# A change to a kernel

A Trainium2 kernel in raw Bass. Each change is traced through the code before it is run; then its result is given, and at the end why.

## The inputs

From the reference program:

~~~python
D_MODEL = 1024
BATCH = 1
SEQ = 256
DEPTH = 2
GRID_W = 64
CTX_LEN = 256
N_EVEN = (DEPTH + 1) // 2
N_ODD = DEPTH // 2
MLSTM_HEADS = 4
MLSTM_DQK = 64
MLSTM_DV = 128
MLSTM_CHUNK = 64
HGRN_HEADS = 4
HGRN_DK = 128
HGRN_DV = 128
HGRN_CHUNK = 32
HYENA_WIDTH = 512
HYENA_GROUPS = 8
HYENA_ORDER = 2
HYENA_EMB = 33
HYENA_FILTER_HIDDEN = 64
HYENA_SHORT = 3
HYENA_TARGET = 1e-2
HYENA_FAST_PCT = 0.3
HYENA_SLOW_PCT = 1.5
RET_HEADS = 4
RET_DQK = 128
RET_DV = 128
RET_CHUNK = 64
ROPE_BASE = 10000.0
N_EXPERTS = 64
TOP_K = 8
EXPERT_HIDDEN = 256
SHARED_HIDDEN = 256
ROUTED_SCALE = 2.5
MOE_BLOCK = 128
DEEPNORM_ALPHA = (2 * DEPTH) ** 0.25
DEEPNORM_BETA = (8 * DEPTH) ** -0.25
EPS = 1e-5
NEG_BIG = -1e30
MLSTM_SPLITS = (MLSTM_HEADS * MLSTM_DQK, MLSTM_HEADS * MLSTM_DQK, MLSTM_HEADS * MLSTM_DV, MLSTM_HEADS * MLSTM_DV, 4 * MLSTM_HEADS)
HGRN_SPLITS = (HGRN_HEADS * HGRN_DK, HGRN_HEADS * HGRN_DV, HGRN_HEADS * HGRN_DK, HGRN_HEADS * HGRN_DK, HGRN_HEADS * HGRN_DV)
~~~

The reference program's inputs, by name, type and shape:

~~~text
x: float32 [1, 256, 1024]
c: float32 [1, 1024]
ctx: float32 [1, 256, 1024]
c_ctx: float32 [1024]
ada_w: float32 [2, 1024, 6144]
ada_b: float32 [2, 6144]
ln_w: float32 [2, 2, 1024]
ln_b: float32 [2, 2, 1024]
even_w_in: float32 [1, 1024, 4112]
mlstm_gate_b: float32 [1, 4, 4]
mlstm_norm_w: float32 [1, 512]
hgrn_lb: float32 [1, 512]
hgrn_norm_w: float32 [1, 512]
even_w_out: float32 [1, 1024, 1024]
odd_w_in: float32 [1, 1024, 3584]
hy_conv_w: float32 [1, 3, 1536]
hy_conv_b: float32 [1, 1536]
hy_f_w1: float32 [1, 33, 64]
hy_f_b1: float32 [1, 64]
hy_f_w2: float32 [1, 64, 64]
hy_f_b2: float32 [1, 64]
hy_f_w3: float32 [1, 64, 64]
hy_f_b3: float32 [1, 64]
hy_f_freq: float32 [1, 64]
hy_f_wout: float32 [1, 64, 2048]
hy_skip: float32 [1, 2, 512]
hy_norm_w: float32 [1, 512]
ret_log_decay: float32 [1, 2, 4]
ret_norm_w: float32 [1, 512]
odd_w_out: float32 [1, 1024, 1024]
router_w: float32 [2, 1024, 64]
router_bias: float32 [2, 64]
exp_w1: float32 [2, 64, 1024, 256]
exp_w3: float32 [2, 64, 1024, 256]
exp_w2: float32 [2, 64, 256, 1024]
sh_w1: float32 [2, 1024, 256]
sh_w3: float32 [2, 1024, 256]
sh_w2: float32 [2, 256, 1024]
~~~

## The kernel

This version passes the check below. Parts that the changes do not touch are left out, as marked.

~~~python
import math
from contextlib import ExitStack
import numpy as np
import concourse.bass as bass
from concourse import mybir
P = 128
D = 1024
KT = D // P
T = 512
NT = T // P
CTX = 256
LAT = 256
TW = 512
HEADS = 4
CHUNK = 32
NCH = T // CHUNK
# ... lines 17 to 50 left out
def shape_tables():
# ... lines 52 to 55 left out
    same = (i[:, None] // CHUNK) == (i[None, :] // CHUNK)
    chunk_of = (i[:, None] // CHUNK == np.arange(P // CHUNK)[None, :]).astype(np.float32)
    iota = np.broadcast_to(np.arange(P, dtype=np.float32), (P, P))
# ... lines 59 to 61 left out
    base = np.concatenate([ident, upper, lower, upper * same, lower * same, chunk_of, iota,
# ... lines 63 to 109 left out
def new_sem(g, name):
    g.n_sems += 1
    sem = g.nc.alloc_semaphore(f"{name}_{g.n_sems}")
    g.sems.append(sem)
    return sem
# ... lines 115 to 133 left out
def load_stage(g):
# ... lines 135 to 139 left out
    with nc.Block() as block:
        @block.sync
        def _(sp):
            for dst, src in loads:
                sp.dma_start(dst, src).then_inc(loaded, 16)
        @block.gpsimd
        def _(pool):
            pool.memset(g.zero_row[:], 0.0).then_inc(zeroed, 1)
            pool.memset(g.ada_rows[:], 0.0).then_inc(zeroed, 1)
            pool.wait_ge(zeroed, 2)
        @block.scalar
        def _(act):
            act.wait_ge(loaded, 16 * len(loads))
            nc.scalar.activation(g.c_act[:], g.c_cols[:], ACT.Silu).then_inc(act_done, 1)
            act.wait_ge(act_done, 1)
class AdaRows:
    PIECES, PER_GROUP = 12, 4
# ... lines 157 to 161 left out
    def load_piece(self, eng, n):
        if n >= self.slots:
            eng.wait_ge(self.used, n - self.slots + 1)
        src = self.g.dram["ada_w"][self.l, n // self.PER_GROUP, n % self.PER_GROUP]
        eng.dma_start(self.ring[:, n % self.slots], src).then_inc(self.loaded[n % self.slots], 16)
# ... lines 167 to 171 left out
        bank = self.g.bank[self.banks[group % 2]]
# ... lines 173 to 204 left out
            def _(sp):
                rows.load(sp)
            @block.tensor
            def _(pe):
                for n in range(rows.PIECES):
                    rows.multiply(pe, n)
            @block.scalar
            def _(act):
                for group in range(3):
                    rows.copy(act, group)
def ada_columns_stage(g, l):
    nc = g.nc
    bias_loaded, turned, added = (new_sem(g, n) for n in ("ada_b_loaded", "ada_turned", "ada_added"))
    with ExitStack() as ctx:
        bias = ctx.enter_context(nc.sbuf_tensor(f"ada_bias{l}", [P, MODS * KT], F32))
        with nc.Block() as block:
            @block.sync
            def _(sp):
                sp.dma_start(bias[:], g.dram["ada_b"][l]).then_inc(bias_loaded, 16)
            @block.tensor
            def _(pe):
                for group in range(3):
                    for c in range(4):
                        last = nc.tensor.transpose(g.bank[group][:, c * P:(c + 1) * P], g.ada_rows[:, group, c * P:(c + 1) * P], g.ident)
                    last.then_inc(turned, 1)
            @block.vector
            def _(dve):
                link = Chain(dve, added)
                dve.wait_ge(bias_loaded, 16)
                mods = g.mods[:, l]
                for group in range(3):
                    dve.wait_ge(turned, group + 1)
                    part = slice(group * 16, group * 16 + 16)
                    src = g.bank[group][:].rearrange("p (c j x) -> p j c x", c=4, x=32)[:, :, :, 0:2]
                    link(nc.vector.tensor_tensor(mods[:, part].rearrange("p (j c) v -> p j c v", j=4), src,
                                                 bias[:, part].rearrange("p (j c) -> p j c", j=4).unsqueeze(3).broadcast_to([P, 4, 4, 2]), ALU.add))
# ... lines 241 to 243 left out
def modulate_stage(g, l, shift, scale, tiles, rows, prefetch):
# ... lines 245 to 247 left out
    turned, modulated, row_ready, row_copied = (new_sem(g, x) for x in ("turned", "modulated", "row_ready", "row_copied"))
    mods = g.mods[:, l]
    with nc.Block() as block:
        @block.sync
        def _(sp):
            prefetch.start(sp)
        @block.tensor
        def _(pe):
            for k in range(KT):
                if k >= 4:
                    pe.wait_ge(modulated, len(streams) * (k - 3))
                for i in tiles:
                    last = nc.tensor.transpose(g.bank[k % 4][:, i * P:(i + 1) * P], g.h[:, i, k * P:(k + 1) * P], g.ident)
                last.then_inc(turned, 1)
            for v in range(2):
                for k in range(KT):
                    col = mods[:, rows * KT + k, v:v + 1].broadcast_to([P, P])
                    last = nc.tensor.matmul(g.bank[4 + 2 * v + k // 4][:, (k % 4) * P:(k % 4 + 1) * P], col, g.ident,
                                            start=True, stop=True)
            last.then_inc(row_ready, 1)
        @block.scalar
        def _(act):
            for k in range(KT):
                act.wait_ge(turned, k + 1)
                for v, a, b in streams:
                    nc.scalar.activation(g.xt[:, k, a:b], g.bank[k % 4][:, a:b], ACT.Identity,
                                         bias=mods[:, shift * KT + k, v:v + 1],
                                         scale=mods[:, scale * KT + k, v:v + 1]).then_inc(modulated, 1)
        @block.vector
        def _(dve):
            dve.wait_ge(row_ready, 1)
            for v in range(2):
                for half in range(2):
                    nc.vector.tensor_copy(g.mod_row[:, v, half * 512:(half + 1) * 512],
                                          g.bank[4 + 2 * v + half][:]).then_inc(row_copied, 1)
# ... lines 283 to 294 left out
        for _ in self.groups[:self.SLOTS]:
            self.load(eng)
def projection_stage(g, weights, jobs, side=None, prefetched=None):
# ... lines 298 to 300 left out
    for gi, (_, kind, tiles, dst, fn) in enumerate(jobs):
        for j in (range(4) if kind == "T" else range(len(tiles))):
            outs.append((gi, kind, tiles, j, dst, fn))
    last_of = {gi: n for n, (gi, *_) in enumerate(outs)}
# ... lines 305 to 309 left out
    silus = [n for n, o in enumerate(outs) if o[-1] == "silu"]
    with ExitStack() as ctx:
# ... lines 312 to 315 left out
        BANKS = 6 if side else 8
        if side:
            side.emptied = emptied
        with nc.Block() as block:
            @block.sync
            def _(sp):
                for gi in range(w_in.next, len(jobs)):
                    if gi >= SLOTS:
                        sp.wait_ge(produced, last_of[gi - SLOTS] + 1)
                    w_in.load(sp)
                if side:
                    side.sync(sp)
            if side:
                @block.gpsimd
                def _(pool):
                    side.load(pool)
            @block.tensor
            def _(pe):
                for n, (gi, kind, tiles, j, dst, fn) in enumerate(outs):
# ... lines 335 to 352 left out
            def _(act):
                for n, (gi, kind, tiles, j, dst, fn) in enumerate(outs):
# ... lines 355 to 357 left out
                    src = g.bank[n % BANKS][:, 0:wd]
                    if fn == "sigmoid":
                        act.wait_ge(produced, n + 1)
                        nc.scalar.activation(dst(j), src, ACT.Sigmoid).then_inc(act_evac, 1)
                    elif fn == "silu":
# ... lines 363 to 366 left out
                        nc.scalar.activation(sig[:, m % 2, 0:wd], src, ACT.Sigmoid).then_inc(squashed, 1)
            @block.vector
            def _(dve):
                for n, (gi, kind, tiles, j, dst, fn) in enumerate(outs):
# ... lines 371 to 373 left out
                    src = g.bank[n % BANKS][:, 0:wd]
                    if fn == "sigmoid":
                        continue
                    if fn == "silu":
                        m = silus.index(n)
                        dve.wait_ge(squashed, m + 1)
                        nc.vector.tensor_tensor(dst(j), src, sig[:, m % 2, 0:wd], ALU.mult).then_inc(dve_evac, 1)
                        continue
                    dve.wait_ge(produced, n + 1)
                    if fn == "heads":
                        src = src.rearrange("p (h d) -> p h d", h=HEADS)
                    if fn == "q_scale" and j < 2:
                        nc.vector.tensor_scalar(dst(j), src, 64.0 ** -0.5, None, ALU.mult).then_inc(dve_evac, 1)
                    else:
                        nc.vector.tensor_copy(dst(j), src).then_inc(dve_evac, 1)
# ... lines 389 to 396 left out
def gates_stage(g, s):
    nc = g.nc
    loaded, made, activated, step, turned = (new_sem(g, x) for x in ("gate_w_loaded", "gates_made", "gate_act", "gate_step", "gate_turned"))
    act_step, moved = new_sem(g, "gate_act_step"), new_sem(g, "gates_moved")
    with ExitStack() as ctx:
# ... lines 402 to 404 left out
        with nc.Block() as block:
            @block.sync
            def _(sp):
                sp.dma_start(wg[:], g.dram["w_gates"]).then_inc(loaded, 16)
                sp.dma_start(gb[:], g.dram["gate_b"]).then_inc(loaded, 16)
            @block.tensor
            def _(pe):
# ... lines 412 to 418 left out
                for d in range(2):
                    for c, src in enumerate((tmp["a"], tmp["m"])):
                        for i in range(NT):
                            at = ((d * 2 + c) * NT + i) * HEADS
                            last = nc.tensor.transpose(g.bank[4][:, at:at + HEADS], src[:, d, i * P:(i + 1) * P],
                                                       g.ident[0:HEADS, 0:HEADS])
                last.then_inc(turned, 1)
            @block.scalar
            def _(act):
                act.wait_ge(made, 1)
                for q in range(4):
                    nc.scalar.activation(tmp["x" if q % 2 else "a"][:, q // 2], g.bank[0][32 * q:32 * q + HEADS, :], ACT.Copy).then_inc(moved, 1)
                act.wait_ge(step, s["n_abs"])
                nc.scalar.activation(tmp["e"][:], tmp["e"][:], ACT.Exp, scale=-1.0).then_inc(act_step, 1)
                act.wait_ge(act_step, 1)
                nc.scalar.activation(tmp["e"][:], tmp["e"][:], ACT.Ln, bias=1.0).then_inc(activated, 1)
                act.wait_ge(turned, 1)
                cols = g.bank[4][:, 0:2 * 2 * NT * HEADS].rearrange("p (d c i) -> p d c i", d=2, c=2)
                nc.scalar.activation(s["a_col"][:], cols[:, :, 0, :], ACT.Copy).then_inc(activated, 1)
                nc.scalar.activation(s["floor_col"][:], cols[:, :, 1, :], ACT.Exp, scale=-1.0).then_inc(activated, 1)
# ... lines 439 to 462 left out
def mlstm_stage(g, s):
    nc = g.nc
    scored, row_max_ready, clamped, exped, weighted, read, summed, step = (
        new_sem(g, x) for x in ("scores_ready", "max_rows_ready", "clamped", "exp_ready", "weights_ready",
                                "scores_used", "values_summed", "dve_step"))
    pool_masked = new_sem(g, "diag_masked")
    units = [(h, d) for h in range(HEADS) for d in range(2)]
    pieces = [(u, j, n, rng) for u, (h, d) in enumerate(units) for j in range(NT)
              for n, rng in enumerate(mlstm_tiles(d, j))]
    tri = {0: g.upper, 1: g.lower}
    with ExitStack() as ctx:
# ... lines 474 to 477 left out
        S = g.bank[0:4]
        ndone = {u: sum(1 for p in pieces if p[0] <= u) for u in range(len(units))}
        ndone[-1] = 0
        with nc.Block() as block:
            @block.sync
            def _(sp):
                sp.dma_start(negsel[:], g.dram["t_negsel"].rearrange("h (a b) -> h a b", a=HEADS)).then_inc(loaded, 16)
            @block.tensor
            def _(pe):
                pe.wait_ge(loaded, 16)
                def scores(u):
# ... lines 489 to 492 left out
                    if d == 0:
                        if u >= 1:
                            pe.wait_ge(weighted, ndone[u - 1])
                        r = slice(64 * (h % 2), 64 * (h % 2) + 64)
                        for j in range(NT):
                            nc.tensor.matmul(S[j][:], s["kT"][r, h // 2, j * P:(j + 1) * P], s["qT"][r, h // 2, :],
                                             start=True, stop=True).then_inc(scored, 1)
# ... lines 500 to 518 left out
            def _(act):
                for n, (u, j, k, (a, b)) in enumerate(pieces):
                    act.wait_ge(clamped, n + 1)
                    w = e[:, u % 2, j, a * P:b * P]
                    nc.scalar.activation(w, w, ACT.Exp).then_inc(exped, 1)
            @block.vector
            def _(dve):
# ... lines 526 to 537 left out
                def weigh(u):
                    h, d = units[u]
                    for n, (uu, j, k, (a, b)) in enumerate(pieces):
# ... lines 541 to 544 left out
                        if k == 0:
                            if d == 0:
                                dve.wait_ge(scored, h * NT + j + 1)
                            link(nc.vector.tensor_tensor(w, w, tri[d], ALU.mult))
                        nc.vector.tensor_tensor(w, w, S[j][:, a * P:b * P], ALU.mult).then_inc(weighted, 1)
                def finish(u):
# ... lines 551 to 561 left out
                    for i in range(NT):
                        src = g.bank[6 + i // 2][:, (i % 2) * 256:(i % 2) * 256 + P]
                        dst = s["y"][:, i, h * P:(h + 1) * P]
                        if d == 0:
                            ins = nc.vector.tensor_scalar(dst, src, inv[:, i:i + 1], None, ALU.mult)
                        else:
                            ins = nc.vector.scalar_tensor_tensor(dst, src, inv[:, i:i + 1], dst, ALU.mult, ALU.add)
# ... lines 569 to 579 left out
def norm_stage(g, y, tiles, groups, center, gate, w_name, mix_base, tag, prefetch=None):
# ... lines 581 to 583 left out
    loaded, step, rooted, turned, copied = (new_sem(g, x) for x in ("norm_w_loaded", "norm_step", "norm_root", "mix_turned", "mix_copied"))
    with ExitStack() as ctx:
# ... lines 586 to 591 left out
        with nc.Block() as block:
            @block.sync
            def _(sp):
                sp.dma_start(w[:], g.dram[w_name]).then_inc(loaded, 16)
                if prefetch:
                    prefetch.start(sp)
            @block.vector
            def _(dve):
                link = Chain(dve, step)
                if center:
                    link(nc.vector.tensor_reduce(st[:, 0], flat, AX.X, ALU.add))
                    link(nc.vector.tensor_scalar(st[:, 0], st[:, 0], 1.0 / width, None, ALU.mult))
                    link(nc.vector.tensor_tensor(flat, flat, st[:, 0].unsqueeze(3).broadcast_to([P, nt, groups, width]), ALU.subtract))
# ... lines 605 to 610 left out
                link(nc.vector.tensor_tensor(flat, flat, st[:, 1].unsqueeze(3).broadcast_to([P, nt, groups, width]), ALU.mult))
                dve.wait_ge(loaded, 16)
                link(nc.vector.tensor_tensor(y, y, w[:].unsqueeze(1).broadcast_to([P, nt, 512]), ALU.mult))
                if gate is not None:
                    link(nc.vector.tensor_tensor(y, y, gate, ALU.mult))
                marks["gated"] = link.n
            @block.scalar
            def _(act):
                act.wait_ge(step, marks["var"])
                nc.scalar.activation(st[:, 1], st[:, 1], ACT.Sqrt).then_inc(rooted, 1)
                for c in range(4):
                    act.wait_ge(turned, c + 1)
                    nc.scalar.activation(g.mix[:, mix_base + c, tiles[0] * P:(tiles[-1] + 1) * P],
                                         g.bank[c][:, 0:nt * P], ACT.Copy).then_inc(copied, 1)
            @block.tensor
            def _(pe):
                pe.wait_ge(step, marks["gated"])
                for c in range(4):
                    for n in range(nt):
                        last = nc.tensor.transpose(g.bank[c][:, n * P:(n + 1) * P], y[:, n, c * P:(c + 1) * P], g.ident)
                    last.then_inc(turned, 1)
def hgrn_stage(g, work, s):
    nc = g.nc
    TILE_CH = P // CHUNK
    SR = 2 * TILE_CH + 1
    (lb_loaded, prep, act_prep, vmasked, zeroed, turned, k1_ready, scored, masked, located, stated, out_ready,
     added) = (new_sem(g, x) for x in (
        "lb_loaded", "hgrn_prep", "hgrn_act", "v_masked", "sc_zeroed", "k1_turned", "k1_ready", "hgrn_scored",
        "hgrn_masked", "s_loc_ready", "state_ready", "hgrn_out_ready", "hgrn_added"))
    lb_step = new_sem(g, "lb_step")
    lb_act = new_sem(g, "lb_act")
    with ExitStack() as ctx:
        sb = lambda n, shape: ctx.enter_context(nc.sbuf_tensor(f"hgrn_{n}", shape, F32))
        lbw = sb("lb", [P, 4, HEADS])
        k, A = (sb(n, [P, HEADS * T]) for n in ("k", "A"))
# ... lines 646 to 652 stand in the diff
        st_more = E.rearrange("p (h s v) -> p h s v", h=HEADS, v=P)
        def state(h, chunk):
            slot = chunk % SR
            return st[:, h, slot] if slot <= TILE_CH else st_more[:, h, slot - TILE_CH - 1]
        def per_chunk(x):
            return x.rearrange("p (c t) -> p c t", t=CHUNK)
        with nc.Block() as block:
            @block.sync
            def _(sp):
                sp.dma_start(lbw[:, 0], g.dram["lb_cols"]).then_inc(lb_loaded, 16)
            @block.scalar
            def _(act):
                act.wait_ge(lb_step, 1)
                nc.scalar.activation(lbw[:, 1], lbw[:, 1], ACT.Exp).then_inc(lb_act, 1)
            @block.vector
            def _(dve):
                link = Chain(dve, lb_step)
                dve.wait_ge(lb_loaded, 16)
                link(nc.vector.tensor_tensor(lbw[:, 1], lbw[:, 0], lbw[:, 0], ALU.subtract))
                dve.wait_ge(lb_act, 1)
                link(nc.vector.reciprocal(lbw[:, 2], lbw[:, 1]))
                link(nc.vector.tensor_tensor(lbw[:, 1], lbw[:, 1], lbw[:, 2], ALU.mult))
                link(nc.vector.tensor_tensor(lbw[:, 2], lbw[:, 1], lbw[:, 1], ALU.subtract))
                link(nc.vector.tensor_scalar(lbw[:, 3], lbw[:, 2], -1.0, 1.0, ALU.mult, ALU.add))
            @block.gpsimd
            def _(pool):
                pool.memset(reset[:], 1.0).then_inc(zeroed, 1)
                pool.wait_ge(zeroed, 1)
                pool.memset(per_chunk(reset[:])[:, :, 0:1], 0.0).then_inc(zeroed, 1)
                pool.memset(sc[:], 0.0).then_inc(zeroed, 1)
                pool.wait_ge(zeroed, 3)
        for d in range(2):
            f = s["f"][d]
            Q2 = f.rearrange("p h t -> p (h t)")
            rev = slice(None, None, -1) if d else slice(None)
            last_t, mid_t = (CHUNK - 1, CHUNK // 2 - 1) if d == 0 else (0, CHUNK // 2)
            tiles = [0, 1, 2, 3] if d == 0 else [1, 0, 3, 2]
            chunk_order = list(range(TILE_CH)) if d == 0 else list(range(TILE_CH))[::-1]
            marks = {}
            ff = f.rearrange("p h t -> p (h t)")
            halves = [slice(0, 2 * T), slice(2 * T, 4 * T)]
            def chunks(half):
                Ac = per_chunk(A[:, half])
                shape = [P, 2 * NCH, CHUNK]
                return Ac, Ac[:, :, mid_t:mid_t + 1].broadcast_to(shape), Ac[:, :, last_t:last_t + 1].broadcast_to(shape)
            prep, act_prep = new_sem(g, "hgrn_prep"), new_sem(g, "hgrn_act")
            with nc.Block() as block:
                @block.vector
                def _(dve):
# ... lines 702 to 709 left out
                    for n, half in enumerate(halves):
                        dve.wait_ge(act_prep, n + 1)
                        for at in range(half.start, half.stop, T):
                            own = slice(at, at + T)
                            link(nc.vector.tensor_tensor_scan(A[:, own][:, rev], reset[:], E[:, own][:, rev], 0.0, ALU.mult, ALU.add))
# ... lines 715 to 717 left out
                    for n, half in enumerate(halves):
                        dve.wait_ge(act_prep, 4 + 2 * n)
                        link(nc.vector.tensor_tensor(Q1[:, half], E[:, half], q[:, half], ALU.mult))
                        marks["Q1", half.start] = link.n
                    for n, half in enumerate(halves):
                        Ac, mid, end = chunks(half)
                        link(nc.vector.tensor_tensor(per_chunk(K1[:, half]), end, Ac, ALU.subtract))
                        marks["K1", half.start] = link.n
                    for n, half in enumerate(halves):
                        dve.wait_ge(act_prep, 7 + 2 * n)
                        link(nc.vector.tensor_tensor(Q2[:, half], E[:, half], q[:, half], ALU.mult))
                    for n, half in enumerate(halves):
                        dve.wait_ge(act_prep, 10)
                        link(nc.vector.tensor_tensor(D1[:, half], D1[:, half], k[:, half], ALU.mult))
                    for n, half in enumerate(halves):
                        dve.wait_ge(act_prep, 11 + n)
                        link(nc.vector.tensor_tensor(K1[:, half], K1[:, half], k[:, half], ALU.mult))
                @block.scalar
                def _(act):
                    for half in halves:
                        act.wait_ge(prep, marks["floor", half.start])
                        nc.scalar.activation(E[:, half], ff[:, half], ACT.Ln).then_inc(act_prep, 1)
                    for half in halves:
                        act.wait_ge(prep, marks["A", half.start])
                        ends = per_chunk(A[:, half])[:, :, last_t]
                        nc.scalar.activation(dend[:, half.start // CHUNK:half.stop // CHUNK], ends, ACT.Exp).then_inc(act_prep, 1)
                        nc.scalar.activation(E[:, half], A[:, half], ACT.Exp).then_inc(act_prep, 1)
                    for n, half in enumerate(halves):
                        act.wait_ge(prep, marks["Q1", half.start])
                        nc.scalar.activation(E[:, half], D1[:, half], ACT.Exp).then_inc(act_prep, 1)
                        act.wait_ge(act_prep, 7 + 2 * n)
                        nc.scalar.activation(D1[:, half], D1[:, half], ACT.Exp, scale=-1.0).then_inc(act_prep, 1)
# ... lines 750 to 757 stand in the diff
            with nc.Block() as block:
                @block.tensor
                def _(pe):
                    def turn_keys(n):
                        i = tiles[n]
                        if n >= 1:
                            pe.wait_ge(k1_ready, n)
                        for h in range(HEADS):
                            at = h * T + i * P
                            last = nc.tensor.transpose(g.bank[0][:, h * P:(h + 1) * P], K1[:, at:at + P], g.ident)
                        last.then_inc(turned, 1)
                        if n >= 1:
                            pe.wait_ge(masked, n * HEADS)
                        for h in range(HEADS):
                            at = h * T + i * P
                            last = nc.tensor.matmul(g.bank[1][:, h * P:(h + 1) * P], D1[:, at:at + P], Q2[:, at:at + P],
# ... lines 774 to 785 stand in the diff
                        if n + 1 < len(tiles):
                            turn_keys(n + 1)
                            locate(n + 1)
                        if n >= 2:
                            pe.wait_ge(added, n - 1)
                        for h in range(HEADS):
                            pe.wait_ge(masked, n * HEADS + h + 1)
                            out = g.bank[6 + n % 2][:, h * P:(h + 1) * P]
                            nc.tensor.matmul(out, sc[:, d, n % 2, h], s["v"][:, i, h * P:(h + 1) * P], start=True, stop=False, skip_group_check=True)
                            for m, c in enumerate(chunk_order):
                                pe.wait_ge(stated, HEADS * (n * TILE_CH + m)) if n or m else pe.wait_ge(state_zeroed, 1)
                                at = h * T + i * P + c * CHUNK
                                last = nc.tensor.matmul(out[c * CHUNK:(c + 1) * CHUNK, :], Q1[:, at:at + CHUNK], state(h, n * TILE_CH + m),
                                                        start=False, stop=m == TILE_CH - 1, skip_group_check=True)
                        last.then_inc(out_ready, 1)
                @block.scalar
                def _(act):
                    for n, i in enumerate(tiles):
                        act.wait_ge(turned, n + 1)
# ... lines 805 to 820 stand in the diff
                    dve.wait_ge(state_zeroed, 1)
                    def add(n):
                        i = tiles[n]
                        dve.wait_ge(out_ready, n + 1)
                        src = g.bank[6 + n % 2][:]
                        if d == 0:
                            nc.vector.tensor_copy(s["y"][:, i], src).then_inc(added, 1)
                        else:
                            nc.vector.tensor_tensor(s["y"][:, i], s["y"][:, i], src, ALU.add).then_inc(added, 1)
                    for n, i in enumerate(tiles):
                        dve.wait_ge(scored, n + 1)
                        for h in range(HEADS):
                            nc.vector.copy_predicated(sc[:, d, n % 2, h], keep.bitcast(U32), g.bank[1][:, h * P:(h + 1) * P]).then_inc(masked, 1)
                        for m, c in enumerate(chunk_order):
                            gc = n * TILE_CH + m
                            for h in range(HEADS):
                                if m == 0:
                                    dve.wait_ge(located, n * HEADS + h + 1)
                                if gc >= 1:
                                    dve.wait_ge(stated, HEADS * (gc - 1) + h + 1)
                                at = h * NCH + i * TILE_CH + c
                                nc.vector.scalar_tensor_tensor(state(h, gc + 1), state(h, gc), dend[:, at:at + 1],
                                                               g.bank[2 + h][:, c * P:(c + 1) * P], ALU.mult, ALU.add).then_inc(stated, 1)
                        if n:
                            add(n - 1)
                    add(len(tiles) - 1)
def residual_stage(g, l, which, tiles, w_out):
    nc = g.nc
    (ln_loaded, produced, step, rooted) = (new_sem(g, x) for x in ("ln_loaded", "y_produced", "ln_step", "ln_root"))
    tag = f"{l}{which}"
    with ExitStack() as ctx:
        ln = ctx.enter_context(nc.sbuf_tensor(f"ln{tag}", [P, 2, D], F32))
        z = ctx.enter_context(nc.sbuf_tensor(f"ln_z{tag}", [P, 2, D], F32))
        stats = ctx.enter_context(nc.sbuf_tensor(f"ln_stats{tag}", [P, 2, 2, 6], F32))
        mv = ctx.enter_context(nc.sbuf_tensor(f"ln_mv{tag}", [P, 4, 4], F32))
        marks = {}
        w = w_out.tile
        with nc.Block() as block:
            @block.sync
            def _(sp):
                sp.dma_start(ln[:], g.dram["ln_rows"][l, which]).then_inc(ln_loaded, 16)
            @block.tensor
            def _(pe):
                pe.wait_ge(w_out.loaded, 16)
                for n, i in enumerate(tiles):
                    for half in range(2):
                        u = 2 * n + half
                        for k in range(KT):
                            last = nc.tensor.matmul(g.bank[u % 8][:], g.mix[:, k, i * P:(i + 1) * P], w[:, k, half * 512:(half + 1) * 512],
                                                    start=k == 0, stop=k == KT - 1)
                        last.then_inc(produced, 1)
            @block.vector
            def _(dve):
                link = Chain(dve, step)
                for n, i in enumerate(tiles):
                    v = 1 if i < 2 else 0
                    zz = z[:, n % 2]
                    for half in range(2):
                        cols = slice(half * 512, (half + 1) * 512)
# ... lines 880 to 895 left out
            def _(act):
                for n, i in enumerate(tiles):
                    act.wait_ge(step, marks[n])
                    nc.scalar.activation(mv[:, n, 3:4], mv[:, n, 2:3], ACT.Sqrt).then_inc(rooted, 1)
def expert_residual_stage(g, l, tiles, r, y_dram):
# ... lines 901 to 916 left out
    with ExitStack() as ctx:
        sb = lambda n, shape: ctx.enter_context(nc.sbuf_tensor(f"xln_{n}{l}", shape, F32))
# ... lines 919 to 923 left out
        with nc.Block() as block:
            @block.sync
            def _(sp):
                load_expert(sp, sh_down, g.dram["experts"][l * (EXPERTS + 1), W13 // PIECE:]).then_inc(sh_down_loaded, 16)
                for u in range(nt * PAIRS):
                    if u >= RING:
                        n, j = (u - RING) // PAIRS, (u - RING) % PAIRS
                        by_pe = min(2 * j + 2, BY_PE)
                        sp.wait_ge(rows_used, n * BY_PE + by_pe)
                        if 2 * j + 2 > BY_PE:
                            sp.wait_ge(rows_added, n * BY_DVE + 2 * j + 2 - BY_PE)
                    sp.dma_start(ring[:, u % RING], rows[u // PAIRS, u % PAIRS]).then_inc(fetched[u % RING], 16)
                    if u == 0:
                        sp.dma_start(ln, g.dram["ln_rows"][l, 1]).then_inc(ln_loaded, 16)
# ... lines 938 to 954 left out
            def _(dve):
                link = Chain(dve, step)
                def gather_up(n):
# ... lines 958 to 969 left out
                    for half in range(2):
                        cols = slice(half * 512, (half + 1) * 512)
# ... lines 972 to 998 left out
            def _(act):
                for n in range(nt):
                    for k in range(BY_PE):
                        nc.scalar.activation(diag[:, n * BY_PE + k], g.ident, ACT.Copy, scale=r["gate"][:, n, k:k + 1]).then_inc(diag_made, 1)
                for n in range(nt):
                    act.wait_ge(step, marks["var", n])
                    nc.scalar.activation(mv[:, n, 3:4], mv[:, n, 2:3], ACT.Sqrt).then_inc(rooted, 1)
                    act.wait_ge(step, marks["scale", n])
                    nc.scalar.activation(z[:, n % 2], z[:, n % 2], ACT.Identity, bias=mv[:, n, 3:4], scale=mv[:, n, 2:3]).then_inc(normed, 1)
def moe_input_stage(g, l, tiles, v_dram):
# ... lines 1009 to 1011 left out
    (row_made, row_copied, stepped, shifted, stored, turned, copied) = (new_sem(g, x) for x in (
# ... lines 1013 to 1015 left out
    with ExitStack() as ctx:
# ... lines 1017 to 1020 left out
        with nc.Block() as block:
            @block.tensor
            def _(pe):
                for n, (which, v, half) in enumerate(rows):
                    if n >= 4:
                        pe.wait_ge(row_copied, n - 3)
                    for j in range(4):
                        col = mods[:, which * KT + 4 * half + j, v:v + 1].broadcast_to([P, P])
                        last = nc.tensor.matmul(g.bank[n % 4][:, j * P:(j + 1) * P], col, g.ident, start=True, stop=True)
                    last.then_inc(row_made, 1)
                for n in range(nt):
                    pe.wait_ge(shifted, n + 1)
                    for half in range(2):
# ... lines 1034 to 1039 left out
                        last.then_inc(turned, 1)
            @block.scalar
            def _(act):
                for n, (which, v, half) in enumerate(rows):
                    act.wait_ge(row_made, n + 1)
                    nc.scalar.activation(row_tile(which, v)[:, half * 512:(half + 1) * 512], g.bank[n % 4][:], ACT.Copy).then_inc(row_copied, 1)
                for u in range(2 * nt):
                    n, half = u // 2, u % 2
                    act.wait_ge(turned, u + 1)
                    nc.scalar.activation(g.xt[:, 4 * half:4 * half + 4, tiles[n] * P:(tiles[n] + 1) * P],
                                         g.bank[4 + u % 4][:].rearrange("p (k t) -> p k t", k=4), ACT.Copy).then_inc(copied, 1)
            @block.vector
            def _(dve):
                link = Chain(dve, stepped)
                for n, i in enumerate(tiles):
                    v = 1 if i < 2 else 0
                    dve.wait_ge(row_copied, 6 * streams.index(v) + 4)
                    link(nc.vector.tensor_tensor(vt[:, n], g.h[:, i], vrow[:, 1, v], ALU.mult))
                    nc.vector.tensor_tensor(vt[:, n], vt[:, n], vrow[:, 0, v], ALU.add).then_inc(shifted, 1)
            @block.sync
            def _(sp):
                for n in range(nt):
                    sp.wait_ge(shifted, n + 1)
                    sp.dma_start(v_dram.rearrange("(n p) d -> n p d", p=P)[n], vt[:, n]).then_inc(stored, 16)
                sp.wait_ge(stored, 16 * nt)
# ... lines 1065 to 1073 left out
def routing_stage(g, l, tiles, r):
# ... lines 1075 to 1077 left out
    (loaded, scored, squashed, step, ranked, marked, indexed, listed, laid, weighed) = (new_sem(g, x) for x in (
# ... lines 1079 to 1085 left out
    with ExitStack() as ctx:
        sb = lambda n, shape, dt=F32: ctx.enter_context(nc.sbuf_tensor(f"router_{n}{l}", shape, dt))
# ... lines 1088 to 1090 left out
        at = 4 * NT * EXPERTS
# ... lines 1092 to 1096 left out
        free, at = r["w"][:, SLOTS - 2], 0
# ... lines 1098 to 1107 left out
        with nc.Block() as block:
            @block.sync
            def _(sp):
                sp.dma_start(rw[:], g.dram["router_w"][l]).then_inc(loaded, 16)
                sp.dma_start(rb, g.dram["router_b"][l]).then_inc(loaded, 16)
                load_expert(sp, shared[:, 0:W13], experts[0, 0:W13 // PIECE]).then_inc(sh_loaded, 16)
                for s in range(SLOTS - 2):
                    load_expert(sp, r["w"][:, s], experts[1 + s]).then_inc(r["expert_loaded"][s], 16)
            @block.vector
            def _(dve):
# ... lines 1118 to 1130 left out
                for n in range(nt):
                    link(nc.vector.tensor_copy(chosen_f[:, n], chosen[:, n]))
                    link(nc.vector.tensor_tensor(onehot[:, n], g.iota_e.unsqueeze(1).broadcast_to([P, TOPK, EXPERTS]),
                                                 chosen_f[:, n].unsqueeze(2).broadcast_to([P, TOPK, EXPERTS]), ALU.is_equal))
# ... lines 1135 to 1141 left out
                link(nc.vector.tensor_tensor(posn, g.bank[3][:, 0:nt * EXPERTS].rearrange("p (n e) -> p n e", n=nt),
                                             odd.unsqueeze(1).broadcast_to([P, nt, EXPERTS]), ALU.add))
                for n in range(nt):
                    link(nc.vector.tensor_tensor(prod, onehot[:, n], posn[:, n].unsqueeze(1).broadcast_to([P, TOPK, EXPERTS]), ALU.mult))
# ... lines 1146 to 1151 left out
                for n in range(nt):
                    if n >= 2:
                        dve.wait_ge(indexed, n - 1)
                    link(nc.vector.tensor_tensor(in_slot[:, n % 2], g.iota[:, 0:SB].unsqueeze(1).broadcast_to([P, TOPK, SB]),
                                                 slot[:, n].unsqueeze(2).broadcast_to([P, TOPK, SB]), ALU.is_equal))
                    marks["slot", n] = link.n
                    link(nc.vector.tensor_tensor(in_block[:, n % 2], g.iota[:, 0:NB].unsqueeze(1).broadcast_to([P, TOPK, NB]),
                                                 blk[:, n].unsqueeze(2).broadcast_to([P, TOPK, NB]), ALU.is_equal))
# ... lines 1160 to 1182 left out
                link(nc.vector.scalar_tensor_tensor(r["gate"][:], r["gate"][:], ROUTED_SCALE, tot[:, 1].unsqueeze(2).broadcast_to([P, nt, TOPK]), ALU.mult, ALU.mult))
# ... lines 1184 to 1186 left out
            def _(pe):
                pe.wait_ge(loaded, 32)
                for n, i in enumerate(tiles):
# ... lines 1190 to 1192 left out
                    last.then_inc(scored, 1)
# ... lines 1194 to 1215 left out
            def _(act):
                for n in range(nt):
                    act.wait_ge(scored, n + 1)
                    nc.scalar.activation(sig[:, n], (g.bank[n % 3] if n < 3 else g.bank[7])[:, 0:EXPERTS], ACT.Sigmoid).then_inc(squashed, 1)
                act.wait_ge(sh_up_ready, 1)
                nc.scalar.activation(silu, g.bank[0][:, 0:n_tok], ACT.Silu).then_inc(sh_silu_ready, 1)
                act.wait_ge(indexed, nt)
                nc.scalar.activation(listing, g.bank[4][0:SB, 0:NB], ACT.Copy).then_inc(listed, 1)
            @block.gpsimd
            def _(pool):
                for n in range(nt):
                    pool.wait_ge(step, marks["slot", n])
                    pool.tensor_tensor(in_slot[:, n % 2], in_slot[:, n % 2], val[:, n].unsqueeze(2).broadcast_to([P, TOPK, SB]), ALU.mult).then_inc(marked, 1)
                for n in range(nt):
                    pool.wait_ge(step, marks["picked"])
                    pool.tensor_tensor(onehot[:, n], onehot[:, n], sig[:, n].unsqueeze(1).broadcast_to([P, TOPK, EXPERTS]), ALU.mult).then_inc(weighed, 1)
def blocks_stage(g, l, n_tok, r, v_dram, y_dram):
# ... lines 1233 to 1243 left out
    with ExitStack() as ctx:
        sb = lambda n, shape, dt=F32: ctx.enter_context(nc.sbuf_tensor(f"blk_{n}{l}", shape, dt))
# ... lines 1246 to 1256 left out
        with nc.Block() as block:
# ... lines 1258 to 1274 left out
            def _(pool):
# ... lines 1276 to 1294 left out
                def turned(b):
                    pool.wait_ge(xt_ready, b + 1)
                    pool.sem_inc(gathers_sent, 1)
                def turn(p, q, again=True):
                    b = DEPTH * p + q
                    before = q - DEPTH + 1
                    turned(b)
# ... lines 1302 to 1313 left out
                for q in range(DEPTH - 1):
                    turned(q)
# ... lines 1316 to 1453 left out
        sb = lambda n, shape, dt=F32: ctx.enter_context(nc.sbuf_tensor(f"moe_{n}{l}", shape, dt))
# ... lines 1455 to 1476 left out
                def _(pool):
                    pool.memset(v1[:, :, :, P:P + 1], 1.0).then_inc(ones, 1)
                    pool.wait_ge(ones, 1)
# ... lines 1480 to 1514 left out
        last = ctx.enter_context(g.nc.sbuf_tensor("hy_next2", [P, 2 * HYW], F32))
# ... lines 1516 to 1524 left out
        for row in (0, LAT + 1):
# ... lines 1526 to 1534 left out
class HyenaFilters:
# ... lines 1536 to 1541 left out
    BANKS = (6, 7)
# ... lines 1543 to 1545 left out
        sb = lambda n, shape: ctx.enter_context(g.nc.sbuf_tensor(f"hyf_{n}", shape, F32))
# ... lines 1547 to 1554 left out
    def load(self, eng):
        for dst, name in self.loads:
            src = self.g.dram[name]
            if name == "t_decay":
                src = src.rearrange("p (a b c) -> p a b c", a=2, b=2)
            eng.dma_start(dst, src).then_inc(self.loaded, 16)
        for prefetch in self.then:
            prefetch.start(eng)
    def sync(self, sp):
        self.shifts.clear_ends(sp)
        for turn, stream in enumerate(STREAM_ORDER):
# ... lines 1566 to 1616 left out
def hyena_stage(g, u, filt, tables, shifts):
# ... lines 1618 to 1621 left out
    with ExitStack() as ctx:
        sb = lambda n, shape: ctx.enter_context(nc.sbuf_tensor(f"hy_{n}", shape, F32))
# ... lines 1624 to 1632 left out
        with nc.Block() as block:
            @block.vector
            def _(dve):
                link = Chain(dve, step)
                def convolve(stream):
                    part = slice(stream * HYW, (stream + 1) * HYW)
# ... lines 1639 to 1699 left out
            def _(act):
                for order in range(2):
                    for c in range(2):
                        for f in range(2):
                            act.wait_ge(kspec, 4 * order + 2 * c + f + 1)
                            nc.scalar.activation(ker[:, order, c, f], g.bank[4 * order + 2 * c + f][:], ACT.Copy).then_inc(kcopied, 1)
class RetentionSide:
# ... lines 1707 to 1710 left out
        at = 2 * size + 4 * LAT + 2 * HEADS
# ... lines 1712 to 1728 left out
    def act(self, act, h):
# ... lines 1730 to 1735 left out
        for d, dst in enumerate((self.decays[:, h], self.back[:, h % 2])):
            self.g.nc.scalar.activation(dst, self.delta[:, d], ACT.Exp, scale=self.lg[:, d, h:h + 1]).then_inc(self.exped, 1)
    def rotate(self, dve, src, i, output):
# ... lines 1739 to 1742 left out
        for h in range(HEADS):
            xs = src[:, h * P:(h + 1) * P].rearrange("p (a b c) -> p a b c", a=2, b=2)
# ... lines 1745 to 1748 left out
        cos = self.tab[:, 0, i].unsqueeze(1).broadcast_to([P, HEADS, P])
        s3 = src.rearrange("p (h d) -> p h d", h=HEADS)
        link(nc.vector.tensor_tensor(s3, s3, cos, ALU.mult))
        link(nc.vector.tensor_tensor(src, src, self.rot, ALU.add))
# ... lines 1753 to 1766 left out
def retention_stage(g, q, k, v, y, e):
    nc = g.nc
    turned, copied, scored, weighted, summed, ycopied = (new_sem(g, x) for x in (
        "qk_turned", "qk_copied", "ret_scored", "ret_weighted", "ret_summed", "ret_copied"))
    with ExitStack() as ctx:
        sb = lambda n, shape: ctx.enter_context(nc.sbuf_tensor(f"ret_{n}", shape, F32))
        qT, kT = sb("qT", [P, HEADS, LAT]), sb("kT", [P, HEADS, T])
        with nc.Block() as block:
# ... lines 1775 to 1787 left out
            def _(pe):
                for h in range(HEADS):
# ... lines 1790 to 1794 left out
                    last.then_inc(turned, 1)
# ... lines 1796 to 1798 left out
                    last.then_inc(turned, 1)
                pe.wait_ge(copied, 2 * HEADS)
                for h in range(HEADS):
                    if h >= 2:
                        pe.wait_ge(weighted, NT * (h - 1))
                    for j in range(NT):
                        nc.tensor.matmul(g.bank[2 * (h % 2) + j // 2][:, (j % 2) * LAT:(j % 2 + 1) * LAT], kT[:, h, j * P:(j + 1) * P], qT[:, h],
                                         start=True, stop=True).then_inc(scored, 1)
# ... lines 1807 to 1810 left out
            def _(act):
                for h in range(HEADS):
                    act.wait_ge(turned, 2 * h + 1)
                    nc.scalar.activation(qT[:, h], g.bank[2 * (h % 2)][:, 0:LAT], ACT.Copy, scale=float(P) ** -0.5).then_inc(copied, 1)
                    act.wait_ge(turned, 2 * h + 2)
                    nc.scalar.activation(kT[:, h], g.bank[2 * (h % 2) + 1][:], ACT.Copy).then_inc(copied, 1)
            @block.vector
            def _(dve):
                for h in range(HEADS):
                    for j in range(NT):
                        dve.wait_ge(scored, h * NT + j // 2 * 2 + 2)
                        nc.vector.tensor_tensor(e[:, h, j], e[:, h, j], g.bank[2 * (h % 2) + j // 2][:, (j % 2) * LAT:(j % 2 + 1) * LAT], ALU.mult).then_inc(weighted, 1)
                    if h >= 1:
                        finish(dve, h - 1)
                finish(dve, HEADS - 1)
# ... lines 1826 to 1857 left out
def build(nc, dram, out):
    g = Net()
    g.nc, g.dram, g.n_sems, g.sems = nc, dram, 0, []
    with ExitStack() as ctx:
        sb = lambda n, shape: ctx.enter_context(nc.sbuf_tensor(n, shape, F32))
        g.h = sb("h", [P, NT, D])
        g.xt = sb("xt", [P, KT, T])
        c0 = 5 * P + P // CHUNK
# ... lines 1866 to 1871 left out
        g.chunk_of = g.base[:, 5 * P:c0]
# ... lines 1873 to 1877 left out
        g.bank = [ctx.enter_context(nc.psum_tensor(f"bank{i}", [P, 512], F32)) for i in range(8)]
# ... lines 1879 to 1893 left out
            def _(sp):
                sp.dma_start(out.rearrange("b (i p) d -> p (b i) d", p=P), g.h[:, 2:4]).then_inc(stored, 16)
                sp.wait_ge(stored, 16)
def on_rows(a):
    return np.ascontiguousarray(np.broadcast_to(a[..., None, :, :] if a.ndim > 1 else a[None, None, :], a.shape[:-2] + (P,) + a.shape[-2:] if a.ndim > 1 else (P, 1) + a.shape))
def layout(i):
# ... lines 1900 to 1908 left out
    a["ln_rows"] = np.broadcast_to(ln[:, :, None], (L, 2, P, 2, D))
# ... lines 1910 to 1917 left out
    for n in ("mlstm_norm_w", "hgrn_norm_w", "ret_norm_w", "hy_norm_w"):
        a[n] = np.broadcast_to(i[n][0][None], (P, 512))
    a["lb_cols"] = i["hgrn_lb"][0].reshape(HEADS, P).T
    a["hy_conv"] = np.broadcast_to(np.concatenate([i["hy_conv_w"][0], i["hy_conv_b"]], 0)[None], (P, 4, 3 * HYW))
# ... lines 1922 to 1925 left out
    a["hy_skip"] = np.broadcast_to(i["hy_skip"][0][None], (P, 2, HYW))
    a["ret_lg"] = np.broadcast_to(i["ret_log_decay"][0][None], (P, 2, HEADS))
    a["router_w"] = i["router_w"].reshape(L, KT, P, EXPERTS).transpose(0, 2, 1, 3)
    a["router_b"] = np.broadcast_to(i["router_bias"][:, None], (L, P, EXPERTS))
# ... lines 1930 to 1935 left out
        row = np.concatenate([up, down], -1)
# ... lines 1937 to 1941 left out
def kernel(**inputs):
# ... lines 1943 to 1946 left out
    dram = {k[3:]: nc.dram_tensor(k, v.shape, F32, kind="ExternalInput").ap() for k, v in arrays.items()}
# ... lines 1948 to 1950 left out
~~~

## The check

Each version is built for the chip and then run in the instruction-level simulator with its race detector on. The run must end, and the outputs must be finite and agree with the reference within bounds. A version can fail by a data race, a semaphore race, a deadlock, NaN or inf, wrong values, a read of memory that it has not written, or a refusal by the build. The simulator fills memory that was never written with NaN and refuses most reads of bytes that still belong to an earlier tile. The race detector takes semaphore waits and drains, with what follows from them, as order. Queue order serves between TensorE's matmuls and transposes, except in the row-tile case below; on another engine it does not order a compute instruction's write after an earlier compute instruction's read, whatever the distance. It also counts as data races, when nothing orders them, two engines on one PSUM bank and 32-partition quadrant, reads included; two matmuls from different row tiles of one tiling mode into one bank and quadrant; and two Pool instructions in which different Q7 cores both read or both write the same 16 partitions, the cores being counted from each operand's start partition. A wait on an engine's compute instruction covers its earlier compute instructions. Most reads of SBUF or PSUM bytes last written under another tensor's name are refused, padding included.

## Change 1, to the kernel above

~~~diff
--- before.py
+++ after.py
@@ -646,7 +646,6 @@
         E, D1, Q1, K1 = (work[:, i * HEADS * T:(i + 1) * HEADS * T] for i in range(4))
         reset = sb("reset", [P, T])
         dend = sb("dend", [P, HEADS * NCH])
-        vmask = sb("vmask", [P, 2, HEADS, TILE_CH * P])
         k1t = sb("k1t", [P, 2, HEADS, P])
         sc = sb("sc", [P, 2, 2, HEADS, P])
         st = sb("state", [P, HEADS, TILE_CH + 1, P])
@@ -750,8 +749,8 @@
                     for half in halves:
                         act.wait_ge(prep, marks["K1", half.start])
                         nc.scalar.activation(K1[:, half], K1[:, half], ACT.Exp).then_inc(act_prep, 1)
-            (vmasked, turned, k1_ready, scored, masked, located, stated, out_ready, added) = (new_sem(g, x) for x in (
-                "v_masked", "k1_turned", "k1_ready", "hgrn_scored", "hgrn_masked", "s_loc_ready", "state_ready",
+            (turned, k1_ready, scored, masked, located, stated, out_ready, added) = (new_sem(g, x) for x in (
+                "k1_turned", "k1_ready", "hgrn_scored", "hgrn_masked", "s_loc_ready", "state_ready",
                 "hgrn_out_ready", "hgrn_added"))
             keep = g.tri_chunk[d]
             state_zeroed = new_sem(g, "state_zeroed")
@@ -774,12 +773,16 @@
                                                     start=True, stop=True)
                         last.then_inc(scored, 1)
                     def locate(n):
+                        i = tiles[n]
                         pe.wait_ge(k1_ready, n + 1)
-                        pe.wait_ge(vmasked, n + 1)
                         if n >= 1:
                             pe.wait_ge(stated, HEADS * TILE_CH * n)
                         for h in range(HEADS):
-                            nc.tensor.matmul(g.bank[2 + h][:], k1t[:, n % 2, h], vmask[:, n % 2, h], start=True, stop=True).then_inc(located, 1)
+                            for c in range(TILE_CH):
+                                own = slice(c * CHUNK, (c + 1) * CHUNK)
+                                last = nc.tensor.matmul(g.bank[2 + h][:, c * P:(c + 1) * P], k1t[own, n % 2, h], s["v"][own, i, h * P:(h + 1) * P],
+                                                        start=True, stop=True)
+                            last.then_inc(located, 1)
                     turn_keys(0)
                     locate(0)
                     for n, i in enumerate(tiles):
@@ -805,16 +808,6 @@
                         if n >= 2:
                             act.wait_ge(located, HEADS * (n - 1))
                         nc.scalar.activation(k1t[:, n % 2], g.bank[0][:].rearrange("p (h t) -> p h t", h=HEADS), ACT.Copy).then_inc(k1_ready, 1)
-                @block.gpsimd
-                def _(pool):
-                    for n, i in enumerate(tiles):
-                        if n >= 2:
-                            pool.wait_ge(located, HEADS * (n - 1))
-                        for h in range(HEADS):
-                            src = s["v"][:, i, h * P:(h + 1) * P].unsqueeze(1).broadcast_to([P, TILE_CH, P])
-                            last = pool.tensor_tensor(vmask[:, n % 2, h].rearrange("p (c v) -> p c v", v=P), src,
-                                                      g.chunk_of.unsqueeze(2).broadcast_to([P, TILE_CH, P]), ALU.mult)
-                        last.then_inc(vmasked, 1)
                 @block.vector
                 def _(dve):
                     nc.vector.memset(st[:, :, 0], 0.0).then_inc(state_zeroed, 1)
~~~

### Trace

**Step 1. The diff, hunk by hunk.**
- Hunk 1 drops the SBUF tensor `vmask`, shape [128, 2, 4, 512] fp32.
- Hunk 2 drops the per-direction semaphore `vmasked`; eight names remain.
- Hunk 3, in `locate(n)` on TensorE: adds `i = tiles[n]`, drops `pe.wait_ge(vmasked, n + 1)`, and replaces one matmul per head by four, c = 0..3. Each reads `k1t[own, n % 2, h]` and `s["v"][own, i, h * P:(h + 1) * P]` and writes `g.bank[2 + h][:, c * P:(c + 1) * P]`. `located` moves to the last of the four.
- Hunk 4 removes the GpSimd block that wrote `vmask`, with `pool.wait_ge(located, HEADS * (n - 1))` and `last.then_inc(vmasked, 1)`.

**Step 2. Space and names.** `vmask` took 2·4·512·4 = 16384 bytes per partition, so SBUF use only shrinks. The earlier line that builds `(lb_loaded, prep, act_prep, vmasked, zeroed, ...)` still stands, and that semaphore simply has no user. The new tuple has eight variables and eight strings. The writer and the reader of `vmask` both leave with hunks 3 and 4.

**Step 3. Waits lost with the removed block.** The Pool wait on `located` kept `vmask[:, n % 2]` from being overwritten while TensorE read it; the tensor is gone. The TensorE wait on `vmasked` ordered those writes before the matmul. Did it also order the writes of `s["v"]` before TensorE? The removed Pool code read `s["v"]` on trip 0 with no wait at all, so `vmasked` carried no order from the writer of `s["v"]` beyond what holds at the entry to this `nc.Block()`. No printed line of `hgrn_stage` writes `s["v"]`. The call of the writing stage is left out. The new reader names the same tensor, columns and tile `i` as the removed one, restricted to 32 partitions at a time.

**Step 4. Values.** `chunk_of` is 1 where `i // CHUNK == c`. Before, column block c of `vmask` held v with the rows outside chunk c set to zero, so bank 2+h block c was the sum over tokens t in chunk c of k1t[t, :]ᵀ v[t, :]. After, `own = slice(c * CHUNK, (c + 1) * CHUNK)` contracts over exactly those 32 tokens. For d = 0, `tiles = [0, 1, 2, 3]`; for d = 1, `[1, 0, 3, 2]`, and `i = tiles[n]` matches the `enumerate(tiles)` of the removed block. The new `i` is local to `locate`, so the outer loop's `i` is unchanged by `locate(n + 1)`.

Do the four `start=True` flags damage each other? The Trainium skill, PSUM — Partial Sum Buffer, states that the first matmul of a group clears the written-bits of the bank on its quadrants and leaves the data. Each matmul here is `start=True, stop=True` on its own 128 columns, nothing accumulates, and c = 0..3 covers columns 0..511. The reader `g.bank[2 + h][:, c * P:(c + 1) * P]` finds every block written.

**Step 5. Semaphore counts.** `last.then_inc(located, 1)` fires once per head, as before: 4 after n = 0, 8 after n = 1, 12 after n = 2, 16 after n = 3. VectorE waits `located >= n * HEADS + h + 1`: 1..4 at n = 0, 9..12 at n = 2, 13..16 at n = 3. ScalarE waits `HEADS * (n - 1)`: 4 at n = 2, 8 at n = 3, before rewriting `k1t[:, n % 2]`. Does an increment on c = 3 cover c = 0..2? The check takes a wait on an engine's compute instruction as covering its earlier compute instructions, so it does. All increments come from one engine and every target is reached, which leaves no deadlock or ambiguous wait.

`pe.wait_ge(k1_ready, n + 1)` orders the ScalarE copy into `k1t[:, n % 2]` before the reads. `pe.wait_ge(stated, HEADS * TILE_CH * n)` is 16, 32, 48 for n = 1, 2, 3, the count of all VectorE reads of banks 2..5 for tile n−1. Those banks are therefore free of VectorE when TensorE rewrites them.

**Step 6. Legality of the new operands.** Stationary [32, 128] and moving [32, 128], both SBUF fp32 for `k1t`, both starting at partition 32c = 0, 32, 64, 96. Output: PSUM [128, 128] from partition 0, 512 bytes inside one 2 KiB bank. The Trainium skill, TensorE: Matmul & The Clock Gate, says the row of the tile position comes from where both operands start, at 0/32/64/96, and that K = 32 slices at 32i land in distinct row groups and run concurrently. The two operands agree in start partition. Starts 0 and 64 with sliced rows appear in `scores` (`r = slice(64 * (h % 2), ...)`), which does not settle 32-row slices or start 96. A builder limit on start 96 is not visible in the printed lines, so no refusal follows from them.

**Step 7. Neighbours on TensorE.** d = 0, n = 0, h = 0, all into bank 2:
- c = 0: rows 0–31, columns 0–127, output partitions 0–127
- c = 1: rows 32–63, columns 128–255, output partitions 0–127
- c = 2: rows 64–95, columns 256–383, output partitions 0–127
- c = 3: rows 96–127, columns 384–511, output partitions 0–127

These are four row tiles of one tiling mode (32 rows, 128 columns), each writing all four quadrants of bank 2. Does anything order c = 0 before c = 1? The waits of `locate` stand above the `h` loop. Inside `for c in range(TILE_CH)` there is no wait, no drain, and c = 0..2 increment nothing, since `last.then_inc(located, 1)` follows the loop. Only queue order remains, and the check excludes queue order across row tiles. Do disjoint columns help? The Trainium skill, PSUM — Partial Sum Buffer, warns that different row tiles cannot use one bank at the same time, that software must synchronise them, and that such writes into one bank and quadrant raise the collision error. The check counts by bank and quadrant, not by column. The pair c = 0, c = 1 is thus an unordered conflict on bank 2.

The same pattern repeats for h = 1..3 on banks 3..5, for n = 1..3 and for d = 1.

**Step 8. Remaining matmuls.** The step from (h, c = 3) to (h+1, c = 0) changes bank, so that pair is apart. The output matmuls `out[c * CHUNK:(c + 1) * CHUNK, :]` use full 128-row operands `Q1[:, at:at + CHUNK]` and differ in output quadrant, in banks 6 and 7, which `locate` never writes. `turn_keys` writes banks 0 and 1. None shares a bank with the new instructions.

**Step 9. Weighing.** Space, counts, values and written bytes close. A refusal over the 32-row slices is possible only through builder behaviour that the printed lines do not show. The row-tile conflict is certain on every schedule, because no semaphore or drain exists between the four matmuls. It should be met at `locate(0)` for d = 0, head 0, bank 2, between c = 0 and c = 1. The forecast is a data race of the PSUM bank kind.

Verdict before the run: it fails with a data race (chance of passing: 4 in 100).

### Result

The version failed with a data race.

~~~text
PsumBankConflict: PSUM bank conflict (core 0): PE WRITE(bank2) and the earlier PE WRITE(bank2) both use PSUM bank 2, partitions 0-31, and nothing orders them: the earlier instruction is PE instruction #697 and engine PE is only synchronized with PE instructions through #692. PSUM collision: two Tensor Engine matmuls from different row tiles (stationary operands at SBUF partitions 0 and 32, tiling mode 32x128) write the same PSUM bank quadrant (partitions 0-127 and 0-127) without ordering. The PE array runs different row tiles of one tiling mode concurrently; on trn2 this is NRT error 1004 (PSUM_COLLISION) at 4 or more fp32 columns per matmul and silently wrong sums at 1-2 columns.
Prior Instruction I-2095 :  PE Matmult wait:S[k1_ready_80]>=1 out=[dt.float32@bank2_set:[[512, 128], [1, 128]]] in=[dt.float32@h_v_set:[[2048, 32], [1, 128]], dt.float32@hgrn_k1t_set:[[1024, 32], [1, 128]]] start_tensor_calc=True stop_tensor_calc=True tile_size=(32, 128) tile_position=(0, 0) 
Current Instruction I-2096 :  PE Matmult out=[dt.float32@bank2_set+128:[[512, 128], [1, 128]]] in=[dt.float32@h_v_set+65536:[[2048, 32], [1, 128]], dt.float32@hgrn_k1t_set+32768:[[1024, 32], [1, 128]]] start_tensor_calc=True stop_tensor_calc=True tile_size=(32, 128) tile_position=(32, 0) 
~~~

## Trying a fix

Step 7 of the trace found this fault. In the message, I-2095 is its c = 0 matmul at tile_position (0, 0), I-2096 its c = 1 matmul at (32, 0), both on bank2. A repair must give each row tile its own bank, with the reader following.

~~~diff
--- before.py
+++ after.py
@@ -781,5 +781,5 @@
                             for c in range(TILE_CH):
                                 own = slice(c * CHUNK, (c + 1) * CHUNK)
-                                last = nc.tensor.matmul(g.bank[2 + h][:, c * P:(c + 1) * P], k1t[own, n % 2, h], s["v"][own, i, h * P:(h + 1) * P],
+                                last = nc.tensor.matmul(g.bank[2 + c][:, h * P:(h + 1) * P], k1t[own, n % 2, h], s["v"][own, i, h * P:(h + 1) * P],
                                                         start=True, stop=True)
                             last.then_inc(located, 1)
@@ -829,10 +829,10 @@
                             for h in range(HEADS):
                                 if m == 0:
-                                    dve.wait_ge(located, n * HEADS + h + 1)
+                                    dve.wait_ge(located, (n + 1) * HEADS)
                                 if gc >= 1:
                                     dve.wait_ge(stated, HEADS * (gc - 1) + h + 1)
                                 at = h * NCH + i * TILE_CH + c
                                 nc.vector.scalar_tensor_tensor(state(h, gc + 1), state(h, gc), dend[:, at:at + 1],
-                                                               g.bank[2 + h][:, c * P:(c + 1) * P], ALU.mult, ALU.add).then_inc(stated, 1)
+                                                               g.bank[2 + c][:, h * P:(h + 1) * P], ALU.mult, ALU.add).then_inc(stated, 1)
                         if n:
                             add(n - 1)
~~~

Bank 2 + c now receives only the row tile at 32c, so queue order serves between heads. Each bank now holds all heads, so VectorE must wait for all four increments of `located`, else its first read would meet TensorE's writes for later heads. Targets 4, 8, 12, 16 are all reached, and `stated` at 16n still frees the banks. Space is unchanged. The remaining risk is a fault in the 32-row operands that the first message hid. Chance of passing: 91 in 100.

The patched version passed the check.

The run confirms that the patched version passes the whole check; it was not run on a chip. The patch cures the fault and keeps `vmask` removed. VectorE gives up its early start on head 0 while later heads are computed. No run tested the raised wait alone. "A repair must give each row tile its own bank" is too strong: a semaphore wait between the row tiles would also order them.

## Why change 1 failed

The rule is the one that step 7 cites: different row tiles may not write one bank and quadrant at the same time, and software must order them. Before the change each of these banks received one 128-row matmul per tile of tokens, so no second row tile existed. A chip would be harmed too: by the page that step 7 cites, the writes raise error 1004 at 4 or more fp32 columns per matmul, and these have 128.

The trace in hindsight. The forecast was right, and step 7 decided it; it holds. Step 3 rested on left-out lines, the call of the stage that writes `s["v"]`; the patched version reads the same operand without `vmasked` and passes, which settles it for the check. Steps 6 and 9 left open a refusal of 32-row slices or of start 96; the build accepted them. The failing run stopped before the outputs were compared, so it did not test step 4's values. The patched version keeps the same operands and agrees with the reference, so the contraction holds.

To carry over. When a full 128-row matmul is split into slices of fewer rows at different start partitions, list the PSUM bank and quadrants that each slice writes: different row tiles of one tiling mode that write a common quadrant of one bank need different banks, or a semaphore wait or drain between them, and disjoint columns do not help. If the bank layout is then swapped, recount the waits of the engine that reads those banks.
